# A change to a kernel

A Trainium2 kernel in raw Bass. Each change is traced through the code before it is run; then its result is given, and at the end why.

## The inputs

From the reference program:

~~~python
D_MODEL = 1024
BATCH = 1
SEQ = 256
DEPTH = 2
HEAD_DIM = 64
HEADS_PER_GROUP = 8
DILATION_GROUPS = ((128, 1), (512, 4), (2048, 16))
N_GROUPS = len(DILATION_GROUPS)
N_ATTN_HEADS = N_GROUPS * HEADS_PER_GROUP
QKV_WIDTH = N_ATTN_HEADS * HEAD_DIM
ATTN_OUT = HEADS_PER_GROUP * HEAD_DIM
CONV_WIDTH = D_MODEL
CONV_K = 3
D_FF = ((8 * D_MODEL // 3) + 127) // 128 * 128
IN_WIDTH = 3 * QKV_WIDTH + 3 * CONV_WIDTH + 2 * D_MODEL
NUM_BUCKETS = 32
MAX_DISTANCE = 2048
BLOCK = 128
N_SUB = 3
EPS = 1e-6
NEG_INF = -1e30
DEPTH_2 = 1
CHUNK = 64
N_HEADS = 16
N_KV_HEADS = 4
WINDOW = 128
WINDOW_CHUNKS = WINDOW // CHUNK
N_BUCKETS = 32
MAX_DISTANCE_2 = 128
LRU_WIDTH = D_MODEL
LRU_BLOCKS = 16
LRU_BLOCK = LRU_WIDTH // LRU_BLOCKS
CONV_WIDTH_2 = 4
LRU_C = 8.0
D_FF_2 = 2816
RMS_EPS = 1e-6
Q_W = N_HEADS * HEAD_DIM
KV_W = N_KV_HEADS * HEAD_DIM
IN_W = Q_W + 2 * KV_W + 2 * LRU_WIDTH
N_BRANCHES = 2
NEG_INF_2 = -1e30
_drawn_inputs = setup_inputs
def setup_inputs(seed=0):
    out = dict(first_inputs(seed))
    for name, value in second_inputs(seed + 1).items():
        if name != "x":
            out[name + "_2"] = value
    return out
def setup_inputs(seed=0):
    import zlib
    import numpy as np
    out = dict(_drawn_inputs(seed))
    spreads = {}
    factors = {'rg_a_b_2': 4.374, 'attn_sinks_2': 8.0, 'ffn2_post_g_2': 3.552}
    for name, (base, spread) in spreads.items():
        noise = np.random.default_rng([zlib.crc32(name.encode()), seed]).standard_normal(out[name].shape)
        drawn = base * np.exp(spread * noise) if base else spread * noise
        out[name] = __import__('jax').numpy.asarray(drawn.astype(out[name].dtype))
    for name, factor in factors.items():
        out[name] = (out[name] * factor).astype(out[name].dtype)
    return out
~~~

## The kernel

This version passes the check below. Parts that the changes do not touch are left out, as marked.

~~~python
import itertools
import math
from contextlib import ExitStack
import concourse.bass as bass
from concourse import mybir
F32 = mybir.dt.float32
F32R = mybir.dt.float32r
ALU = mybir.AluOpType
ACT = mybir.ActivationFunctionType
AX = mybir.AxisListType.X
P = 128
T = 256
# ... lines 13 to 25 left out
BASE = [sum(UNITS[k] for k in STAGES[:s]) for s in range(len(STAGES))]
NORMS = len(STAGES)
STEPS = 16
SPREAD = ("c", "q", "g", "c", "q", "g", "c", "q", "g", "c", "ga", "g", "gc", "ga")
# ... lines 30 to 128 left out
def build(nc, a, out):
    ctx = ExitStack()
    with ctx:
        def sb(name, shape, dt=F32, where=None):
            return (where or ctx).enter_context(nc.sbuf_tensor(name, shape, dt))
        def sem(name):
            return ctx.enter_context(nc.semaphore(name))
# ... lines 136 to 155 left out
        ident = sb("ident", [P, P])
# ... lines 157 to 172 left out
            S = sb("S", [P, 2, 768], F32, r)
# ... lines 174 to 225 left out
        def gate_home2(kind, j):
            return f2 if kind == "gc" else f3 if j % 2 else f1
# ... lines 228 to 243 left out
        PA = ctx.enter_context(nc.psum_tensor("PA", [P, 1024], F32))
        PB = ctx.enter_context(nc.psum_tensor("PB", [P, 1024], F32))
        PC = ctx.enter_context(nc.psum_tensor("PC", [P, 2048], F32))
        prod = [PA[:, 0:512], PA[:, 512:1024], PC[:, 1536:2048]]
        both = [PA[:, :], PC[:, 0:1024], PC[:, 1024:2048]]
        MOD = PB[:, 512:528]
        SC = PC[:, 0:1024]
        PT = PB[:, 0:768]
        OB = PC[:, 1024:1280]
        OT = PC[:, 1280:1536]
        RA = PB[:, 512:1024]
        RX = PC[:, 1536:2048]
# ... lines 256 to 260 left out
        def pair(i):
            return PB if i % 2 else PA
# ... lines 263 to 271 left out
        hi_done, lo_done, unit_done = sem("hi_done"), sem("lo_done"), sem("unit_done")
# ... lines 273 to 283 left out
        v_done, qa_done, qk_done = sem("v_done"), sem("qa_done"), sem("qk_done")
# ... lines 285 to 289 left out
        sg_done, m32_done = sem("sg_done"), sem("m32_done")
# ... lines 291 to 318 left out
        TAIL1 = [("ga", 0), ("ga", 1), ("ya", 0), ("gc", 0), ("yc", 0), ("gc", 1), ("yc", 1),
                 ("ga", 2), ("ga", 3), ("ya", 1), ("gc", 2), ("yc", 2), ("gc", 3), ("yc", 3)]
        TAIL2 = [(k, j) for j in range(4) for k in ("ga", "gc", "ya", "yc")]
        TAIL2 = TAIL2[:2] + TAIL2[4:5] + TAIL2[2:4] + TAIL2[5:]
        def tail_banks(tail, wide):
            n, out_ = 0, []
            for kind, j in tail:
                if kind == "ya" and wide:
                    out_.append(PC[:, 0:1024])
# ... lines 328 to 350 left out
        def _(sp):
            def load(n, *srcs):
                if n >= 3:
                    sp.wait_ge(lo_done, n - 2)
                elif n == 1:
# ... lines 356 to 409 left out
            def mixer(s, l):
# ... lines 411 to 426 left out
                tail(s, TAIL_AT1, TAIL1,
                     {"ga": (win_v[l], 3 * QKV + 4 * D, UC), "ya": (wao_v[l], 0, 512),
                      "gc": (win_v[l], 3 * QKV + 3 * D, UC), "yc": (wco_v[l], 0, UC)}, wo_v[l], s + 1)
# ... lines 430 to 440 left out
            tail(7, TAIL_AT2 + 1, TAIL2[1:],
                 {"ga": (wgate2_v[0], D, UC), "ya": (wao2_v[0], 0, UC), "gc": (wgate2_v[0], 0, UC),
# ... lines 443 to 451 left out
        def _(gp):
            gp.memset(ident[:, :], 0.0).then_inc(const_done, 1)
# ... lines 454 to 461 left out
            gp.affine_select(out=ident[:, :], in_=ident[:, :], compare_op=ALU.not_equal, fill=1.0,
# ... lines 463 to 479 left out
            def load_bias(n, block_, free):
                gp.wait_ge(*free)
                if block_ == 1:
                    src = bass.AP(scr1.tensor, n * 384, [[1, P], [8 * 384, 3], [1, 256]])
# ... lines 484 to 486 left out
                src = bass.AP(scr2.tensor, 2 * n * 384, [[1, P], [384, 2], [1, 256]])
# ... lines 488 to 519 left out
        def _(act):
            A = nc.scalar.activation
            def split(n):
                act.wait_ge(raw_full[n % 3], RAW_FULL[n])
                if PREV[n] >= 0:
                    act.wait_ge(unit_done, finished(PREV[n]))
                A(parts_of(n)[0], raw[:, n % 3, :], ACT.Copy).then_inc(hi_done, 1)
            def after(n):
                act.wait_ge(unit_done, finished(n))
            def ones_wide():
                A(ones_w[:, :], ident[:, :], ACT.Identity, scale=0.0, bias=1.0).then_inc(ones_rdy, 1)
# ... lines 531 to 552 left out
            def post_of(s, t):
                return (("p", s, t), lambda h: PC[:, t * D + h * 512:t * D + (h + 1) * 512],
# ... lines 555 to 563 left out
            def apply(Aq, t, between=None):
# ... lines 565 to 571 left out
                def evict(c):
                    return A(ub[:, c, :], PC[:, t * D + c * P:t * D + (c + 1) * P], ACT.Identity,
# ... lines 574 to 597 left out
            def change(s, between, behind):
# ... lines 599 to 606 left out
                elif s == 5:
# ... lines 608 to 617 left out
                elif s == 6:
# ... lines 619 to 625 left out
                elif s == 7:
# ... lines 627 to 711 left out
            def tail(s, at, units, banks, to_gate, gbias, mH, m32, n0, per_chunk):
                b = BASE[s] + at
                for n, (kind, j) in enumerate(units):
# ... lines 715 to 722 left out
                    if kind in ("ga", "gc"):
                        dst = to_gate(kind, j)
                        if gbias is None:
                            A(dst[:, :], banks[n], ACT.Sigmoid).then_inc(sg_done, 1)
                        else:
                            for m in range(2):
                                c = gbias + (KC if kind == "ga" else 0) + 2 * j + m
                                i = A(dst[:, m * T:(m + 1) * T], banks[n][:, m * T:(m + 1) * T],
                                      ACT.Sigmoid, bias=vec[:, c:c + 1])
                            i.then_inc(sg_done, 1)
                    elif kind == "yc":
# ... lines 734 to 738 left out
                    elif kind != "yc":
# ... lines 740 to 750 left out
            A(cs[:, :], PA[:, 512:512 + KC], ACT.Silu).then_inc(cs_done, 1)
# ... lines 752 to 787 left out
            def mixer(s, l):
# ... lines 789 to 832 left out
                tail(s, TAIL_AT1, TAIL1, BANK1, lambda kind, j: gates[j] if kind == "ga" else f3, None,
# ... lines 834 to 865 left out
            after(b + 2)
            queries(0, prod[2])
            split(b + 5)
            def gate2(dst, kind, j, o):
                for m in range(2):
                    c = V_BG + (KC if kind == "ga" else 0) + 2 * j + m
                    i = A(dst[:, m * T:(m + 1) * T], o[:, m * T:(m + 1) * T], ACT.Sigmoid, bias=vec[:, c:c + 1])
                i.then_inc(sg_done, 1)
            def recurrent_gates(j):
                act.wait_ge(rg_mm, j + 1)
                if j:
                    act.wait_ge(lru_v, 6 * j - 1)
                for m in range(2):
                    c = 2 * j + m
                    A(ra[:, m * T:(m + 1) * T], RA[:, m * T:(m + 1) * T], ACT.Sigmoid,
                      bias=vec[:, V_BA + c:V_BA + c + 1])
                    g = A(ig[:, m * T:(m + 1) * T], RX[:, m * T:(m + 1) * T], ACT.Sigmoid,
                          bias=vec[:, V_BX + c:V_BX + c + 1])
                g.then_inc(lru_a, 1)
            def lru(j, stage):
                if stage == 0:
                    act.wait_ge(lru_v, 6 * j + 1)
                    A(lt, lw, ACT.Tanh, scale=-1.0)
                    A(ra, lw, ACT.Exp).then_inc(lru_a, 1)
                elif stage == 1:
                    act.wait_ge(lru_v, 6 * j + 3)
                    A(lt, lw, ACT.Sqrt).then_inc(lru_a, 1)
                else:
                    act.wait_ge(lru_v, 6 * j + 5)
                    A(cH[:, 2 * j:2 * j + 2, :].rearrange("p c t -> p (c t)"), lw, ACT.Copy).then_inc(cH_done, 1)
            def gelu(j):
                act.wait_ge(gc_done, j + 1)
                A(gl, gl, ACT.Gelu_apprx_tanh).then_inc(gl_done, 1)
            for hu in range(2 * len(SPREAD)):
                t, c, u = tick_of(hu), chunk_of(hu), hu // 2 - 1
                j, i = divmod(hu - 2, 6)
                if i == 4 and 0 <= j < 4:
                    after(b + 3 + u)
                    if j:
                        act.wait_ge(lru_v, 6 * j - 1)
                    A(gl, prod[(1, 0, 1, 0)[j]], ACT.Copy).then_inc(gc_done, 1)
                if t is not None:
                    tick(2, 32, 0, t, STEPS)
                if c is not None:
                    chunk_T(8 + c, c, oH2)
                if i == 5 and 0 <= j < 4:
                    gelu(j)
                if i == 3 and j >= 0:
# ... lines 914 to 920 stand in the diff
                if hu % 2 == 0 and u >= 0:
# ... lines 922 to 930 stand in the diff
                after(b + 16)
                gate2(f3, "ga", 1, prod[2])
                split(b + 19)
            tail(7, TAIL_AT2 + 3, TAIL2[3:], BANK2[3:], gate_home2, V_BG, mH2, m322, 8, last_chunks)
            change(7, wo_between(7), mixer_behind(8))
            ffn(8, 5)
            change(8, nothing, nothing)
        @block.vector
        def _(dve):
            V = nc.vector
            def split(n):
                dve.wait_ge(hi_done, n + 1)
                h, l = parts_of(n)
                V.tensor_tensor(l, raw[:, n % 3, :], h.bitcast(F32), ALU.subtract).then_inc(lo_done, 1)
            def low_part(n, half):
                h, l = parts_of(n)
                c = slice(half * 1024, (half + 1) * 1024)
                dve.wait_ge(hi_done, n + 1)
                i = V.tensor_tensor(l[:, c], raw[:, n % 3, c], h[:, c].bitcast(F32), ALU.subtract)
                if half:
                    i.then_inc(lo_done, 1)
                else:
                    i.then_inc(first_low, 1)
            def after(n):
                dve.wait_ge(unit_done, finished(n))
            def gate_low(p):
                dve.wait_ge(gate_h, p + 1)
                V.tensor_tensor(gate_lo, acc[:, 2 * D:3 * D], gate_hi.bitcast(F32), ALU.subtract).then_inc(gate_l, 1)
            def ada_unit(col, w, done):
                o = acc[:, col:col + UC]
                V.tensor_scalar(o, w[:, 0, :], cs[:, 0:1], None, ALU.mult)
                for k in range(1, KC):
                    dve.drain()
                    i = V.scalar_tensor_tensor(o, w[:, k, :], cs[:, k:k + 1], o, ALU.mult, ALU.add)
                i.then_inc(done, 1)
            def ada(unit):
                if unit is None:
                    return
                n = ada_no(*unit)
                if n in TWICE:
                    dve.wait_ge(ada_full2, (TWICE.index(n) + 1) * 16)
                    ada_unit(unit[1] * UC, ada_b, ada_used)
                else:
                    dve.wait_ge(raw_full[3], ada_full(n) * 16)
                    ada_unit(unit[1] * UC, raw[:, 3, :].rearrange("p (k f) -> p k f", k=KC), ada_used)
            def mods(p):
                l, s = divmod(p, 3)
                dve.wait_ge(mod_done, p + 1)
# ... lines 979 to 984 left out
            def gates_in(p):
                dve.wait_ge(gate_mm, p + 1)
                dve.wait_ge(gb_full, (p + 1) * 16)
                V.tensor_tensor(gate_b[:, 0:512], PB[:, 0:512], gate_b[:, 0:512], ALU.add)
                V.tensor_tensor(gate_b[:, 512:1024], PB[:, 512:1024], gate_b[:, 512:1024], ALU.add)\
# ... lines 990 to 998 left out
            def normed(Aq, t):
# ... lines 1000 to 1003 left out
                elif Aq == 1:
# ... lines 1005 to 1008 left out
            def apply(Aq, t):
# ... lines 1010 to 1012 left out
                for c in range(4, KC):
                    src = PC[:, t * D + c * P:t * D + (c + 1) * P]
# ... lines 1015 to 1030 left out
            def add_gated(s, t, halves=(0, 1)):
                for h in halves:
                    xh = x[:, t, h * 512:(h + 1) * 512]
                    d_ready(dve, s, t, h)
                    dve.drain()
                    V.tensor_tensor(f1[:, :], PC[:, t * D + h * 512:t * D + (h + 1) * 512],
                                    gate_b[:, h * 512:(h + 1) * 512], ALU.mult)
                    dve.drain()
                    V.scalar_tensor_tensor(xh, f1[:, :], 1.0 if STAGES[s] == "mix1" else 0.5, xh,
                                           ALU.mult, ALU.add).then_inc(x_done, 1)
            def final_norm(t):
                rs = recip(("f", 5, t))
                if t == 0:
                    dve.wait_ge(fin_full, 16)
                for h in range(2):
                    xh = x[:, t, h * 512:(h + 1) * 512]
                    V.scalar_tensor_tensor(xh, xh, rs, final_b[:, h * 512:(h + 1) * 512], ALU.mult, ALU.mult)\
                        .then_inc(x_done, 1)
            def post_gained(s, t):
                if t == 0:
                    dve.wait_ge(gb_full, (s + 1) * 16)
                for h, f in enumerate((f1, f3)):
                    dve.wait_ge(sq_done, squared(s, t, h))
                    V.tensor_tensor(f[:, :], PC[:, t * D + h * 512:t * D + (h + 1) * 512],
                                    gate_b[:, h * 512:(h + 1) * 512], ALU.mult)
            def post_added(s, t, between=None):
                rs = recip(("p", s, t))
                for h, f in enumerate((f1, f3)):
                    xh = x[:, t, h * 512:(h + 1) * 512]
                    V.scalar_tensor_tensor(xh, f[:, :], rs, xh, ALU.mult, ALU.add).then_inc(x_done, 1)
                    if h == 0 and between is not None:
                        between()
            def add_postnorm(s, t):
                dve.drain()
                post_gained(s, t)
                post_added(s, t)
            def change(s, early, midway, between, behind):
                Aq = s + 1
                if s < 5:
                    add_gated(s, 0)
                    midway()
                    normed(Aq, 0)
                    between()
                    mods(Aq)
                    lows(Aq, 0, (0,))
                    add_gated(s, 1, (0,))
                    lows(Aq, 0, (1,))
                    add_gated(s, 1, (1,))
                    lows(Aq, 0, (2, 3))
                    normed(Aq, 1)
                    apply(Aq, 1)
# ... lines 1082 to 1089 stand in the diff
                    add_gated(s, 1, (1,))
                    lows(Aq, 0, (2,))
                    low_part(BASE[s + 1] + 1, 0)
                    lows(Aq, 0, (3,))
                    low_part(BASE[s + 1] + 1, 1)
                    final_norm(1)
                    apply(Aq, 1)
                    behind()
                    split(BASE[s + 1] + 3)
                    recip(("n", Aq, 0))
                    recip(("n", Aq, 1))
                elif s == 6:
                    early()
                    add_postnorm(s, 0)
                    normed(Aq, 0)
                    dve.drain()
                    post_gained(s, 1)
                    post_added(s, 1, lambda: lows(Aq, 0, (0,)))
                    lows(Aq, 0, (1, 2, 3))
                    normed(Aq, 1)
                    apply(Aq, 1)
                elif s == 7:
                    add_postnorm(s, 0)
                    split(BASE[s + 1])
                    apply(Aq, 0)
                    split(BASE[s + 1] + 1)
                    add_postnorm(s, 1)
                    apply(Aq, 1)
                    behind()
                    split(BASE[s + 1] + 3)
                    recip(("n", Aq, 0))
                    recip(("n", Aq, 1))
                else:
                    early()
                    for t in range(2):
                        add_postnorm(s, t)
                if s < 5 or s == 6:
                    behind()
            def ffn(s, fo, first=None):
                b = BASE[s]
                mid, end = ffn_ada(s)
                def mult(i, t):
                    dve.wait_ge(sil_done, (fo * NG + i) * 2 + t + 1)
                    gate, value = sg[:, t, :], pair(i)[:, t * 512 + UC:(t + 1) * 512]
                    if s - 1 in BARE:
                        E = STAT[("n", s, t)]
                        V.scalar_tensor_tensor(hs[:, t, :], value, rstd[:, E:E + 1], gate, ALU.mult, ALU.mult)\
                            .then_inc(h32_done, 1)
# ... lines 1138 to 1182 left out
            def tick(blk, st0, s0, k, buse, n=4):
                if k < n:
# ... lines 1185 to 1190 left out
                    elif s % 2 == 0:
# ... lines 1192 to 1233 left out
            def tail(s, at, units, banks, to_gate, mH, mL, m32, ya, wide, n0, sg0, per_chunk, ada_):
                sgn = sg0
                b = BASE[s] + at
                for n, (kind, j) in enumerate(units):
# ... lines 1238 to 1242 left out
                    if kind in ("ga", "gc"):
                        sgn = sgn + 1
                    elif kind == "ya":
                        dve.wait_ge(sg_done, sgn)
                        if wide:
                            for e in range(2):
                                V.tensor_tensor(ya[:, e * 512:(e + 1) * 512], banks[n][:, e * 512:(e + 1) * 512],
                                                to_gate("ga", e)[:, :], ALU.mult)
                        else:
                            V.tensor_tensor(ya[:, :], banks[n], to_gate("ga", j)[:, :], ALU.mult)
                    else:
                        dve.wait_ge(sg_done, sgn)
                        V.tensor_tensor(m32[:, :], banks[n], to_gate("gc", j)[:, :], ALU.mult)
# ... lines 1256 to 1269 left out
            for n, u in enumerate((0, 2, 4, 5, 7)):
                if n == 2:
                    dve.wait_ge(rowsT, 1)
                    V.tensor_copy(vec[:, :], PA[:, 0:384]).then_inc(vec_done, 1)
# ... lines 1274 to 1290 left out
            def small_terms():
                dve.wait_ge(lines_mm, 1)
                for g in range(4):
                    V.tensor_copy(lines[0:(16 if g == 3 else 8), g, :], PC[0:(16 if g == 3 else 8), g * 512:g * 512 + 384])
# ... lines 1295 to 1310 left out
            def mixer(s, l):
                b = BASE[s]
                V.tensor_copy(cwl[:, :], vec[:, l * 24 + V_CONV:l * 24 + V_CONV + 24])
                for n in range(18):
                    if n == 12:
                        gates_in(s)
                    if n >= 6:
                        dve.wait_ge(qa_done, l * 12 + n - 5)
                        o = (k1 if n % 2 else q1)[:, (n - 6) // 2 * 2:(n - 6) // 2 * 2 + 2, :]
                        V.tensor_tensor(o, both[n % 3].rearrange("p (c e t) -> p c e t", c=2, e=2)[:, :, 0, :], o,
                                        ALU.add).then_inc(qk_done, 1)
# ... lines 1322 to 1374 left out
                tail(s, TAIL_AT1, TAIL1, BANK1, lambda kind, j: gates[j] if kind == "ga" else f3,
# ... lines 1376 to 1378 left out
            def ffn_change(s, late, behind):
# ... lines 1380 to 1387 left out
                elif s == 6:
# ... lines 1389 to 1413 left out
            def lru(j, stage):
                if stage == 0:
                    dve.wait_ge(lru_a, 3 * j + 1)
                    for m in range(2):
                        i = V.tensor_scalar(lw[:, m * T:(m + 1) * T], ra[:, m * T:(m + 1) * T],
                                            lamk[:, 0, 2 * j + m:2 * j + m + 1], None, ALU.mult)
                    i.then_inc(lru_v, 1)
                    V.tensor_tensor(ig, ig, xc, ALU.mult).then_inc(lru_v, 1)
                elif stage == 1:
                    dve.wait_ge(lru_a, 3 * j + 2)
                    V.tensor_tensor(lw, ra, ra, ALU.mult)
                    dve.drain()
                    V.scalar_tensor_tensor(lw, lw, 1.0, lt, ALU.add, ALU.mult).then_inc(lru_v, 1)
                elif stage == 2:
                    dve.wait_ge(lru_a, 3 * j + 3)
                    V.tensor_tensor(lt, lt, ig, ALU.mult).then_inc(lru_v, 1)
                    dve.drain()
                    for m in range(2):
                        V.tensor_tensor_scan(lw[:, m * T:(m + 1) * T], ra[:, m * T:(m + 1) * T],
                                             lt[:, m * T:(m + 1) * T], 0.0, ALU.mult, ALU.add)
                    dve.drain()
                    dve.wait_ge(gl_done, j + 1)
                    V.tensor_tensor(lw, lw, gl, ALU.mult).then_inc(lru_v, 1)
                else:
                    dve.wait_ge(cH_done, 8 + j + 1)
                    V.tensor_tensor(cL[:, 2 * j:2 * j + 2, :].rearrange("p c t -> p (c t)"), lw,
                                    cH[:, 2 * j:2 * j + 2, :].rearrange("p c t -> p (c t)").bitcast(F32),
                                    ALU.subtract).then_inc(lru_v, 1)
            def conv2(j, c):
                after(b + 3 + 3 * j)
                V.tensor_copy(cpad[:, :, 4:], prod[1 - j % 2].rearrange("p (c t) -> p c t", c=2)).then_inc(cp_done, 1)
                if c is not None:
                    chunk_T(8 + c, c, oH2, oL2)
                dve.drain()
                for m in range(2):
                    c = 2 * j + m
                    V.tensor_scalar(xc[:, m * T:(m + 1) * T], cpad[:, m, 1:1 + T],
                                    vec[:, V_CONV2 + c:V_CONV2 + c + 1], vec[:, V_CONVB2 + c:V_CONVB2 + c + 1],
                                    ALU.mult, ALU.add)
                taps2(j, (1,))
            def taps2(j, taps):
                for tap in taps:
                    dve.drain()
                    for m in range(2):
                        c = V_CONV2 + 8 * tap + 2 * j + m
                        i = V.scalar_tensor_tensor(xc[:, m * T:(m + 1) * T], cpad[:, m, 1 + tap:1 + tap + T],
                                                   vec[:, c:c + 1], xc[:, m * T:(m + 1) * T], ALU.mult, ALU.add)
                if taps[-1] == 3:
                    i.then_inc(xc_done, 1)
            for hu in range(2 * len(SPREAD)):
                t, c, u = tick_of(hu), chunk_of(hu), (hu - 3) // 2
                j, i = divmod(hu - 2, 6)
                if t is not None:
                    tick(2, 32, 0, t, 8, STEPS)
                if i == 0 and 0 <= j < 4:
                    conv2(j, c)
                if i == 1 and 0 <= j < 4:
                    taps2(j, (2, 3))
                if i == 4 and 1 <= j < 4:
                    lru(j - 1, 3)
                    dve.drain()
                if i == 4 and 0 <= j < 4:
                    lru(j, 0)
                if i == 5 and 0 <= j < 4:
                    lru(j, 1)
                if i == 2 and 1 <= j < 4 or i == 1 and j == 4:
                    lru(j - 1, 2)
                if i == 0 and j == 4 and c is not None:
                    chunk_T(8 + c, c, oH2, oL2)
                if hu % 2 == 1 and u >= 0:
                    split(b + 6 + u)
# ... lines 1485 to 1492 stand in the diff
            ffn_change(8, ffn(8, 5), nothing)
        @block.tensor
        def _(pe):
            MM = nc.tensor.matmul
            def arrive(n):
                pe.wait_ge(lo_done, n + 1)
            def mm3(o, n, c0, w, xh, xl, first, last):
                wh, wl = parts_of(n)
                MM(o, wh[:, c0:c0 + w], xl, start=first, stop=False, skip_group_check=True)
                MM(o, wl[:, c0:c0 + w], xh, start=False, stop=False, skip_group_check=True)
                return MM(o, wh[:, c0:c0 + w], xh, start=False, stop=last, skip_group_check=True)
            def tok3(o, n, c0, w, xh, xl, first, last):
                wh, wl = parts_of(n)
                MM(o, xl, wh[:, c0:c0 + w], start=first, stop=False, skip_group_check=True)
                MM(o, xh, wl[:, c0:c0 + w], start=False, stop=False, skip_group_check=True)
                return MM(o, xh, wh[:, c0:c0 + w], start=False, stop=last, skip_group_check=True)
            def need(Aq, t, k):
                pe.wait_ge(nl_done, Aq * 8 + t * 4 + k // 2 + 1)
            def tile_of(v, k, t):
                return v[:, k, t * P:(t + 1) * P]
            def half(n, o, m, xh, xl, nk=KC, cw=UC):
                for kk in range(nk):
                    i = mm3(o[:, m * T:(m + 1) * T], n, kk * cw + m * P, P, xh[:, kk, :], xl[:, kk, :],
                            kk == 0, kk == nk - 1)
                return i
            def unit(n, o, xh, xl, nk=KC, cw=UC):
                arrive(n)
                for m in range(cw // P):
                    i = half(n, o, m, xh, xl, nk, cw)
                i.then_inc(unit_done, 1)
            def unit_both(n, o):
                arrive(n)
                wh, wl = parts_of(n)
                for m in range(2):
                    for kk in range(KC):
                        c = slice(kk * UC + m * P, kk * UC + (m + 1) * P)
                        MM(o[:, m * 512:(m + 1) * 512].rearrange("p (e t) -> p e t", e=2), wh[:, c], nn[:, :, kk, :],
                           start=kk == 0, stop=False, skip_group_check=True)
                        i = MM(o[:, m * 512:m * 512 + T], wl[:, c], nh[:, kk, :], start=False, stop=kk == KC - 1,
                               skip_group_check=True)
                i.then_inc(unit_done, 1)
            def wide(n, o, kh, t, first, last, Aq=None, mid=None):
                halves = n in HALVED
                if halves:
                    pe.wait_ge(first_low, HALVED.index(n) + 1)
                else:
                    arrive(n)
                for e in range(2):
# ... lines 1541 to 1551 left out
            def mods(p, part):
                pe.wait_ge(ada_used, ada_no(p, 7) + 1)
                for c in range(4 * part, 4 * part + 4):
                    i = MM(MOD[:, c:c + 1], acc[:, c * P:(c + 1) * P], ones[:, 0:1], start=True, stop=True)
                if part == 3:
                    i.then_inc(mod_done, 1)
            def gate_sums(p):
                pe.wait_ge(gate_l, p + 1)
                pe.wait_ge(ones_rdy, (p + 1) // 3 + 1)
                for h in range(2):
                    o, c = PB[:, h * 512:(h + 1) * 512], slice(h * 512, (h + 1) * 512)
                    MM(o, ones_w[:, :], gate_lo[:, c], start=True, stop=False, skip_group_check=True)
                    i = MM(o, ones_w[:, :], gate_hi[:, c], start=False, stop=True, skip_group_check=True)
                i.then_inc(gate_mm, 1)
            def turn_x(Aq, t):
                bare = Aq - 1 in BARE
                src = x[:, t, :] if bare else norm_tiles(Aq)[0]
                for h in range(2):
# ... lines 1570 to 1573 left out
                    for c in range(4 * h, 4 * h + 4):
                        i = nc.tensor.transpose(PC[:, t * D + c * P:t * D + (c + 1) * P], src[:, c * P:(c + 1) * P],
                                                ident[:, :])
                    i.then_inc(tn_done, 1)
            def ffn(s, fo, first=None):
                b = BASE[s]
                def up(i, kh, t, Aq=None, mid=None):
# ... lines 1581 to 1584 left out
                    elif kh:
                        m.then_inc(gu0_done, 1)
                def turn_h(i, t):
                    pe.wait_ge(h32_done, (fo * NG + i) * 2 + t + 1)
                    for f in range(2):
                        m = nc.tensor.transpose(turned(i)[:, t, f], hs[:, t, f * P:(f + 1) * P], ident[:, :])
                    m.then_inc(hT_done, 1)
                def down(i, t, h):
# ... lines 1593 to 1595 left out
                    for f in range(2):
                        m = tok3(PC[:, t * D + h * 512:t * D + (h + 1) * 512], n, f * D + h * 512, 512,
# ... lines 1598 to 1600 left out
                    elif i == NG - 1:
# ... lines 1602 to 1643 left out
            def tick(blk, st0, s0, k, v, taken=None, n=4):
                if k < n:
# ... lines 1646 to 1649 left out
                    for g, (qt, qc, p0, kt, kc, _) in enumerate(parts(blk, s)):
                        c0 = g * w if blk == 1 else g * 512 + 256 - w
                        i = MM(SC[:, c0:c0 + w], qt[p0:p0 + HD, qc, (s % 2) * P:(s % 2 + 1) * P],
                               kt[p0:p0 + HD, kc, 0:w], start=True, stop=True, skip_group_check=True)
                    i.then_inc(sc_done, 1)
                if 1 <= k <= n:
# ... lines 1656 to 1660 left out
                    for b in range(len(parts(blk, s)) * nb):
                        c0 = b * P if blk == 1 else b // nb * (width(s) + 1) + b % nb * P
                        i = nc.tensor.transpose(PT[:, b * P:(b + 1) * P], S[:, s % 2, c0:c0 + P], ident[:, :])
                    i.then_inc(t_done, 1)
                if 2 <= k:
# ... lines 1666 to 1673 left out
                    for g in range(len(ps)):
                        for kb in range(nb):
                            lone = blk == 2
                            c0 = (s % 2) * P + (g * HD if lone else 0)
                            i = MM(OB[:, c0:c0 + HD], pT[:, (g * nb + kb) * P:(g * nb + kb + 1) * P],
                                   v[:, kb, ps[g][5]:ps[g][5] + HD],
                                   start=(kb == 0 and (lone or g == 0)),
                                   stop=(kb == nb - 1 and (lone or g == len(ps) - 1)), skip_group_check=True)
                    i.then_inc(av_done, 1)
            def chunk_T(n, ring, o_need):
                pe.wait_ge(o_done, o_need)
                if n is not None:
                    pe.wait_ge(ol_done, n)
                for t in range(2):
                    i = nc.tensor.transpose(OT[:, t * P:(t + 1) * P], otok[:, ring, t, :], ident[:, :])
                i.then_inc(ot_done, 1)
            def tail(s, at, units, banks, oH, oL, wide_, first_unit, nka, taken, first_yc=None):
                for n, (kind, j) in enumerate(units):
                    k = BASE[s] + at + n
                    if n == 0:
                        first_unit(k, banks[n])
                    elif kind in ("ga", "gc"):
                        unit(k, banks[n], nh, nl)
                    elif kind == "ya":
                        pe.wait_ge(ol_done, taken)
                        unit(k, banks[n], oH, oL, nk=nka, cw=512 if wide_ else UC)
                    elif j == 0 and first_yc is not None:
                        first_yc(k, banks[n])
                    else:
                        unit(k, banks[n], cH, cL)
            def out_proj(s, mH, mL, n0):
                b = BASE[s] + UNITS[STAGES[s]] - 4
                def part(j, t):
                    arrive(b + j)
                    pe.wait_ge(mL_done, n0 + j + 1)
                    for h in range(2):
                        for kk in range(2):
                            m = tok3(PC[:, t * D + h * 512:t * D + (h + 1) * 512], b + j, kk * D + h * 512, 512,
                                     tile_of(mH, 2 * j + kk, t), tile_of(mL, 2 * j + kk, t),
                                     j == 0 and kk == 0, j == 3 and kk == 1)
                        if j == 3 and (t, h) != (1, 1):
                            m.then_inc(d_done, 1)
                    if t:
                        m.then_inc(unit_done, 1)
                for j in range(4):
                    part(j, 0)
                pe.wait_ge(m32_done, n0 + 4)
                if s < 5:
                    mods(s + 1, 0)
                for j in range(3):
                    part(j, 1)
                    if s < 5:
                        mods(s + 1, j + 1)
                    if j == (1 if s == 7 else 2):
                        turn_x(s + 1, 0)
                part(3, 1)
# ... lines 1730 to 1735 stand in the diff
                for r in range(3):
                    i = nc.tensor.transpose(PA[:, r * P:(r + 1) * P], rows[:, r, :], ident[:, :])
                i.then_inc(rowsT, 1)
            def ada_cols_of(u):
                w = first_ada(u)
                pe.wait_ge(raw_full[u] if u < 4 else ada_in[u - 4], 16)
                for f in range(2):
                    for k in range(KC):
                        i = MM(MOD[:, 2 * u + f:2 * u + f + 1], w[:, k, f * P:(f + 1) * P], cs[:, k:k + 1],
                               start=k == 0, stop=k == KC - 1, skip_group_check=True)
                i.then_inc(ada_p, 1)
            for n, u in enumerate((0, 2, 4, 5, 7)):
                if n == 0:
# ... lines 1749 to 1763 stand in the diff
                    MM(PC[0:8, g * 512:g * 512 + 384], relt1[:, g * 8:(g + 1) * 8], oneh1[:, g * 384:(g + 1) * 384],
                       start=True, stop=True)
                MM(PC[0:16, 1536:1920], relt2[:, :], oneh2[:, :], start=True, stop=True).then_inc(lines_mm, 1)
            def mixer(s, l):
                b = BASE[s]
                def value(n, t, Aq=None, mid=None):
                    m = wide(b + n, pair(1 - n // 2 % 2)[:, t * 512:(t + 1) * 512], n % 2, t, n % 2 == 0, n % 2 == 1,
                             Aq, mid)
                    if t:
                        m.then_inc(unit_done, 1)
                value(0, 0, s)
                value(1, 0, s, lambda: turn_x(s, 1))
                value(0, 1, s)
                value(1, 1, s)
                for n in range(2, 6):
                    if n == 4:
                        pe.wait_ge(v_done, l * 3 + 1)
                    value(n, 0)
                    value(n, 1)
                for n in range(12):
                    if n == 0:
                        pe.wait_ge(v_done, l * 3 + 2)
                    unit_both(b + 6 + n, both[n % 3])
                    if n == 5:
                        pe.wait_ge(v_done, l * 3 + 3)
                        gate_sums(s)
                st0 = l * STEPS
                pe.wait_ge(gate_rdy, s + 1)
                for j in range(4):
                    c = b + 18 + 3 * j
                    for u in range(3):
                        arrive(c + u)
# ... lines 1796 to 1803 stand in the diff
                def first_unit(k, o):
                    unit(k, o, nh, nl)
                    chunk_T(l * 4 + 3, 1, st0 + 16)
                tail(s, TAIL_AT1, TAIL1, BANK1, oH1, oL1, True, first_unit, 4, l * 4 + 4)
                out_proj(s, mH1, mL1, l * 4)
            for l in range(DEPTH):
                ffn(3 * l, 2 * l, None if l else bias_lines)
                mixer(3 * l + 1, l)
                ffn(3 * l + 2, 2 * l + 1)
            ffn(6, 4)
            b = BASE[7]
            def values2(t, Aq):
                arrive(b)
                for k in range(KC):
                    need(Aq, t, k)
# ... lines 1819 to 1824 stand in the diff
            unit(b + 1, prod[1], nh, nl)
            unit(b + 2, prod[2], nh, nl)
            def bank_free(u):
                if u == 0:
                    pe.wait_ge(kq_done, 1)
                elif u == 13:
                    pe.wait_ge(lru_a, 3 * 3 + 1)
                elif SPREAD[u - 2] == "c":
                    pe.wait_ge(cp_done, (u - 2) // 3 + 1)
                elif SPREAD[u - 2] == "q":
                    pe.wait_ge(kq_done, (u - 2) // 3 + 3)
                elif SPREAD[u - 2] == "g":
                    pe.wait_ge(gc_done, (u - 2) // 3 + 1)
                else:
                    pe.wait_ge(sg_done, 17)
            for hu in range(2 * len(SPREAD)):
                u, m = divmod(hu, 2)
                t, c, k, o = tick_of(hu), chunk_of(hu), b + 3 + u, prod[(u + 1) % 2 if u < 13 else 2]
                if m == 0:
                    arrive(k)
                    if u != 1:
                        bank_free(u)
                for kk in range(KC):
                    if kk == KC // 2 and c is not None:
                        chunk_T(8 + c if c else None, c % 2, 32 + 2 * c + 2)
                    i = mm3(o[:, m * T:(m + 1) * T], k, kk * UC + m * P, P, nh[:, kk, :], nl[:, kk, :],
                            kk == 0, kk == KC - 1)
                if m == 1:
                    i.then_inc(unit_done, 1)
                if t is not None:
                    if t == 0:
                        pe.wait_ge(ks_done, 1)
                    if t < STEPS and t % 4 == 0:
                        pe.wait_ge(kq_done, 2 + t // 4)
                    tick(2, 32, 0, t, v2, 8 + t // 2 - 1 if t % 2 == 0 and t >= 4 else None, STEPS)
                for j in range(4):
                    if hu == CONV_AT[j] + 2:
                        if j == 0:
                            pe.wait_ge(wrg_full, 4 * 16)
                        pe.wait_ge(xc_done, j + 1)
                        for e in range(2):
                            MM(RA[:, e * T:(e + 1) * T], wrg[:, 0, 2 * j + e, :], xc[:, e * T:(e + 1) * T],
                               start=True, stop=True, skip_group_check=True)
                            g = MM(RX[:, e * T:(e + 1) * T], wrg[:, 1, 2 * j + e, :], xc[:, e * T:(e + 1) * T],
                                   start=True, stop=True, skip_group_check=True)
# ... lines 1870 to 1875 stand in the diff
                for m in range(2):
                    for kk in range(KC):
                        if m == 0 and kk == 6:
                            pe.wait_ge(lru_v, 6 * 4)
                        i = mm3(o[:, m * T:(m + 1) * T], k, kk * UC + m * P, P, cH[:, kk, :], cL[:, kk, :],
                                kk == 0, kk == KC - 1)
                i.then_inc(unit_done, 1)
            tail(7, TAIL_AT2 + 3, TAIL2[3:], BANK2[3:], oH2, oL2, False, first_unit, KC, 16, first_recurrent)
            out_proj(7, mH2, mL2, 8)
            ffn(8, 5)
def _bias_tables(np):
    def bucket1(dist):
        d = np.maximum(dist, 1).astype(np.float32)
        large = 16 + (np.log(d / 16) / np.log(2048 / 16) * 16).astype(np.int32)
        return np.where(dist < 16, dist, np.minimum(large, 31))
    m = np.arange(384)
    one1 = np.zeros((33, 3, 384), np.float32)
    for g, (window, dil) in enumerate(((128, 1), (512, 4), (2048, 16))):
        d = m - 127
        ok = (d >= 0) & (d <= window) & (d % dil == 0)
        b = bucket1(np.maximum(d, 0))
        one1[b[ok], g, m[ok]] = 1.0
        one1[32, g, ~ok] = NEG
    one2 = np.zeros((32, 384), np.float32)
    rel = 127 - m
    starts = [0, 1, 2, 3, 4, 5, 6, 7, 8, 12, 16, 23, 32, 46, 64, 91]
    b = np.searchsorted(starts, np.abs(rel), side="right") - 1 + np.where(rel > 0, 16, 0)
    one2[b, m] = 1.0
    return one1.reshape(33, 3 * 384), one2
def kernel(**inputs):
    import numpy as np
    import concourse.bacc as bacc
    from concourse.bass_utils import run_bass_kernel_spmd as run
    nc = bacc.Bacc("TRN2", target_bir_lowering=False, num_devices=1)
    one1, one2 = _bias_tables(np)
    arrays, args = {}, {}
    for name, value in [*inputs.items(), ("onehot_1", one1), ("onehot_2", one2)]:
        v = np.ascontiguousarray(value)
        arrays[f"in_{name}"] = v
        args[name] = nc.dram_tensor(f"in_{name}", v.shape, F32, kind="ExternalInput").ap()
    out = nc.dram_tensor("out_y", (T, D), F32, kind="ExternalOutput").ap()
    build(nc, args, out)
    r = run(nc, [arrays], core_ids=[0])
    return r.results[0]["out_y"].reshape(1, T, D)
~~~

## The check

Each version is built for the chip and then run in the instruction-level simulator with its race detector on. The run must end, and the outputs must be finite and agree with the reference within bounds. A version can fail by a data race, a semaphore race, a deadlock, NaN or inf, wrong values, a read of memory that it has not written, or a refusal by the build. The simulator fills memory that was never written with NaN and refuses most reads of bytes that still belong to an earlier tile.

## Change 1, to the kernel above

~~~diff
--- before.py
+++ after.py
@@ -914,7 +914,7 @@
                     recurrent_gates(j)
                 if i == 3 and 1 <= j < 4:
                     lru(j - 1, 2)
-                if i == 0 and j >= 1:
+                if i == 0 and 1 <= j < 4:
                     lru(j - 1, 1)
                 if i == 4 and 0 <= j < 4:
                     lru(j, 0)
@@ -922,9 +922,11 @@
                     after(b + 3 + u)
                     if SPREAD[u] == "q":
                         queries(u // 3 + 1, prod[(u + 1) % 2])
-                    elif SPREAD[u] in ("ga", "gc"):
+                    split(b + 6 + u)
+                    if i == 0 and j == 4:
+                        lru(j - 1, 1)
+                    if SPREAD[u] in ("ga", "gc"):
                         gate2(f1 if SPREAD[u] == "ga" else f2, SPREAD[u], 0, prod[1])
-                    split(b + 6 + u)
                 if i == 1 and j == 4:
                     lru(j - 1, 2)
             def last_chunks():
@@ -1082,8 +1084,8 @@
                 elif s == 5:
                     add_gated(s, 0)
                     midway()
+                    split(BASE[s + 1])
                     final_norm(0)
-                    split(BASE[s + 1])
                     lows(Aq, 0, (0,))
                     add_gated(s, 1, (0,))
                     lows(Aq, 0, (1,))
@@ -1485,8 +1487,8 @@
                 if i == 3 and c is not None:
                     chunk_T(8 + c, c, oH2, oL2)
             def last_chunks():
+                lru(3, 3)
                 split(b + 19)
-                lru(3, 3)
             tail(7, TAIL_AT2 + 3, TAIL2[3:], BANK2[3:], gate_home2, mH2, mL2, m322, ya2, False, 8, 19, last_chunks,
                  None)
             wo_change(7, lambda: split(BASE[8] + 2))
@@ -1730,6 +1732,12 @@
             pe.wait_ge(const_done, 8)
             pe.wait_ge(c_full, 16)
             MM(PA[:, 512:512 + KC], crow[:, :], ident[0:KC, 0:KC], start=True, stop=True).then_inc(c_turned, 1)
+            wide_ident = bass.AP(ident[:, :].tensor, ident[:, :].offset, [ident[:, :].ap[0], [0, 4], [1, P]])
+            def warm(n, bank):
+                for _ in range(n):
+                    MM(bank.rearrange("p (e q) -> p e q", e=4), ident[:, :], wide_ident, start=True, stop=True,
+                       skip_group_check=True)
+            warm(4, PC[:, 1024:1536])
             pe.wait_ge(cs_done, 1)
             def rows_turned():
                 pe.wait_ge(in_full, 18 * 16)
@@ -1749,15 +1757,22 @@
                     ada_cols_of(1)
                     rows_turned()
                 if n == 1:
+                    warm(3, PC[:, 1024:1536])
                     ada_cols_of(3)
+                if n == 2:
+                    warm(1, PC[:, 1024:1536])
                 if n == 3:
                     turn_x(0, 0)
                     ada_cols_of(6)
+                    warm(1, PC[:, 1024:1536])
+                if n == 4:
+                    warm(1, PC[:, 1024:1536])
                 pe.wait_ge(ada_d, n + 1)
                 for c in (2 * u, 2 * u + 1):
                     i = MM(MOD[:, c:c + 1], acc[:, c * P:(c + 1) * P], ones[:, 0:1], start=True, stop=True)
             i.then_inc(mod_done, 1)
             turn_x(0, 1)
+            warm(1, PA[:, 512:1024])
             def bias_lines():
                 pe.wait_ge(rel_full, 4 * 16)
                 for g in range(3):
@@ -1796,8 +1811,8 @@
                         half(c + u, prod[u], 0, nh, nl)
                         if u == 0 and j:
                             chunk_T(l * 4 + j - 1 if j > 1 else None, (j - 1) % 2, st0 + 4 * j)
-                        if j == 0 and u == 0:
-                            pe.wait_ge(qk_done, 12 * (l + 1))
+                        if j == 0 and u < 2:
+                            pe.wait_ge(qk_done, 12 * l + 11 + u)
                         tick(1, st0, 4 * j, 2 * u, v1, l * 4 + j if j else None)
                         half(c + u, prod[u], 1, nh, nl).then_inc(unit_done, 1)
                         tick(1, st0, 4 * j, 2 * u + 1, v1)
@@ -1819,6 +1834,7 @@
                     m = tok3(prod[0][:, t * UC:(t + 1) * UC], b, k * UC, UC, tile_of(nh, k, t), tile_of(nl, k, t),
                              k == 0, k == KC - 1)
                 return m
+            warm(2, PB[:, 0:512])
             values2(0, 7)
             turn_x(7, 1)
             values2(1, 7).then_inc(unit_done, 1)
@@ -1870,6 +1886,7 @@
                         g.then_inc(rg_mm, 1)
             def first_unit(k, o):
                 pe.wait_ge(ol_done, 16)
+                pe.wait_ge(sg_done, 18)
                 unit(k, o, oH2, oL2)
             def first_recurrent(k, o):
                 arrive(k)
~~~

### Trace

1. The hunks in order.
 - ACT loop, `lru(j - 1, 1)`: restricted to `1 <= j < 4`; the j == 4 call moves into the even-hu block, after `split(b + 6 + u)` and before `gate2`. Touches lt, lw, lru_a, hi_done, sg_done.
 - DVE `change`, s == 5: `split(BASE[s + 1])` before `final_norm(0)`. Touches lo_done, x_done.
 - DVE `last_chunks`: `lru(3, 3)` before `split(b + 19)`. Touches cL, lru_v, lo_done.
 - PE prologue: `wide_ident` and `warm` defined; warm(4) on PC[:, 1024:1536], then warms between the ada products, one on PA[:, 512:1024] after `turn_x(0, 1)`.
 - PE mixer: the `qk_done` wait splits into two, for u = 0 and 1.
 - PE before `values2`: warm(2) on PB[:, 0:512].
 - PE tail-2 `first_unit`: an extra `sg_done >= 18` wait.

2. ACT order at i == 0, j == 4: hu - 2 = 24, so hu = 26, u = 12, SPREAD[12] = "gc". Formerly lru(3,1), then `after(b + 15)`, gate2, split(b + 18). Now after(b + 15), split(b + 18), lru(3,1), gate2. Is lru(3,1) still issued exactly once? For j == 4, i == 0 only hu = 26 fits, it is even and u = 12 >= 0, so yes. For "q" units, queries then split is unchanged. For "ga" (u = 10, hu = 22) split(b + 16) now precedes gate2.

3. Can the delayed lru(3,1) form a cycle? It waits `lru_v >= 21`, raised by DVE lru(3,1) at hu = 25. Its lru_a becomes 12, which DVE stage 2 awaits (`3 * j + 3` = 12) at hu = 27. ACT now first needs unit b + 15 complete. PE unit u = 12 is hu 24 and 25; its bank_free is SPREAD[10] = "ga", `sg_done >= 17`, met by the gate2 at hu = 22. Nothing there needs lru_a 12. PE unit 13 waits `lru_a >= 10`, which is stage 0 of j = 3: `3 * 3 + 1`, already issued at ACT hu = 24 (i = 4, j = 3). Split(b + 18) on ACT needs raw_full and unit_done of PREV; PREV's table is left out. It was previously issued after gate2 with no dependency on lru, so only unit waits and raw loads matter, and PE has no wait on lru_a 12 before the tail. The loop closes without a cycle.

4. Split before gate2 at u = 10: split(b + 16) might wait for a unit needing sg_done 17. b + 16 is unit u = 13. PE units 11 and earlier: bank_free(12) needs sg_done 17, so unit b + 15 comes after gate2. If PREV of b + 16 were b + 15 or later this would lock, but raw is a three-slot ring and the passing code calls `after(b + 13)` at this point; parts_of's ring is left out. At u = 12, split(b + 18) precedes gate2 #18. Which units need 18? Unit 13 waits lru_a, and first_unit, now at k = BASE + TAIL_AT2 + 3, waits sg_done 18. Split(b + 18) would need a PREV at or past that unit to lock. In the tail the ACT calls split(b + 19) after unit b + 16, and the loop's split(b + 6 + u) follows unit b + 3 + u, a lead of three. PREV at lead three or more is at most b + 15, already awaited. For u = 10, PREV is at most b + 13, also awaited. That pattern closes both.

5. First_unit's new wait: banks. With u = 12 and u = 13, `o = prod[1]` and prod[2]; "gc" reads prod[1], second gate. BANK2's first tail bank is not printed. sg_done before the stage: two mixers give 8 each, 16; "ga" 17, "gc" 18. gate2 number 18 happens in ACT hu = 26 after lru(3,1), itself resting on DVE hu = 25. PE enters first_unit after hu = 27, having issued all ticks. DVE lru(3,1) at hu 25 needs lru_a 11, ACT lru(3,0) needs lru_v 19, DVE stage 0, lru_a 10, rg_mm 4, PE's gates at CONV_AT[3] + 2, earlier than the tail. The wait is reachable, and it restores the order that the reordered gate2 loosened.

6. DVE s == 5: split(BASE[6]) waits hi_done, writes a weight part; final_norm(0) scales x[:, 0] and raises x_done. ACT must issue its split for BASE[6] without x_done from final_norm(0). The printed ACT change at s == 5 is cut. Does ACT issue the hi split behind a wait for final_norm's x_done? At s == 7 DVE the analogous order is add_postnorm, split, apply. The deciding lines are left out. add_gated(5, 0) and midway still precede both, and the recip in final_norm needs ACT's squares either way.

7. DVE last_chunks: lru(3,3) waits `cH_done >= 12`, increments lru_v to 24. ACT lru stage 2 waits `lru_v >= 23`, which DVE stage 2 supplies at i == 1, j == 4, hu = 27, and ACT issues its lru(3,2) at hu 27 too, before the tail. It does not depend on split(b + 19). PE first_recurrent's `lru_v >= 24` is met sooner. ACT's split(b + 19) comes in last_chunks, after unit b + 16, independent of lru_v 24. No cycle. Is the read of lw after its write drained? cH_done is raised by an ACT copy of lw that itself waited on lru_v 23, so lw is complete.

8. Warm operand: `ident[:, :].ap[0]`, [0, 4], [1, P]: 128 partitions, 4 × 128 = 512 columns; step 0 inside a partition is a read repeat. Output is one 512-fp32 bank split as (e q). Both F32 and no fp32 downcast. ident was written by gpsimd: memset and affine_select, both preceding the PE wait `const_done >= 8`. The preceding MM already reads ident[0:KC, 0:KC], so const_done 8 covers it if it counts the affine_select; the transposes of rows use the full 128 × 128 with only that wait, so it does.

9. Warm banks. PC[:, 1024:1536] is PC's third bank. turn_x(0,0) writes PC[:, 0:1024]; turn_x(0,1) writes PC[:, 1024:2048] on PE afterwards, in queue order, with transposes that overwrite. Who else reads the third bank before then? apply(0, 1) comes after tn_done. The warms at n = 3 and 4 precede turn_x(0,1). MOD is PB bank 1, rows PA bank 0, cs input PA bank 1. None of these share the third PC bank. Without the warms, any other engine's read of it before turn_x would be of nothing written.

10. warm(1, PA[:, 512:1024]): ACT read `PA[:, 512:512 + KC]` for Silu, raising cs_done; PE waited `cs_done >= 1`. That closes reading. vec copy reads PA[:, 0:384], bank 0, a different bank. The next user of PA bank 1 is ffn up on PE, with start=True expected.

11. warm(2, PB[:, 0:512]) before values2. PB bank 0 in ffn 6 holds pair products of odd groups, read by ACT silu and DVE mult. PE waits h32_done for each group before turning and `down`; h32_done follows mult's read of value and of sg, which follows the silu read of gate. All groups are turned before ffn ends, so both readers are done. PB bank 0 is also PT and `turned(i)` may live there; its home is left out. The hT copy must have finished before down reads it on PE, so its PSUM read is ordered too. Between ffn 6 and stage 7, are mods(7) read from MOD? That is bank 1. Gate sums write PB bank 0 only for s in mixers.

12. qk wait: units n = 0..11 each raise qk_done by 1, in order n, DVE even n into q1, odd into k1. Old: 12(l + 1) before the first tick. New: u = 0 waits 12l + 11, u = 1 waits 12l + 12. n = 10 is q1 chunks 4:6, n = 11 is k1 chunks 4:6 (`(n - 6) // 2 * 2` in DVE numbering n - 6 = 11 → 10, sliced o chunk [10 // 2 ...]: with DVE n = 17, 11 // 2 * 2 = 10, so twelve chunks, k1[10:12]). Correction: twelve chunks each, 24 heads at two per chunk, group g in chunks 4g..4g+3.

13. Which chunks do ticks 0 and 1 read? tick(1, st0, 0, 0) and the second with k = 1 both run between u = 0's wait and u = 1's. Each step s takes three parts, one per group; chunk 11 belongs to the last heads, 22 and 23. Step s = 0 and 1 should read heads in pair 0: chunks 0, 4, 8; 16 steps are 8 heads × 2 halves. So the missing chunk 11 is first needed at head 6. The PSUM side remains: both[n % 3] for n = 11 is both[2] = PC[:, 1024:2048]. SC = PC[:, 0:1024] = both[1], last used by n = 10, qk_done 12l + 11 closes it. PT is PB. OB = PC[:, 1024:1280], in both[2], is written only for `2 <= k`, at u = 1 tick k = 2, after the wait for 12l + 12.

14. prod: u = 0 writes PA[:, 0:512], u = 1 writes PA[:, 512:1024], both[0], n = 9. u = 1's wait stands after half(c + 1, prod[1], 0), unaffected. u = 2 is prod[2] = PC[:, 1536:2048], after the wait. The second tick's score rows for groups 0 to 2 at w 256: columns 0:768 in SC, banks 0 and 1 only. Other semaphores in tick lines 1646-1649 are left out.

15. Weighing. Every added PE write closes on a printed wait; the reorderings free waits rather than add cycles. The residue is the unseen PREV, ACT's s == 5 order and BANK2. The riskiest new access is the score write into SC while DVE may still read both[2]; `qk_done, 12 * l + 11` plus the bank split closes it. The forecast is a pass.

Verdict before the run: it passes the check (chance of passing: 80 in 100).

### Result

The version passed the check. It also gave the right result on a Trainium2 chip.

## Why change 1 passed

A near version failed with a data race:

~~~text
PsumBankConflict: PSUM bank conflict (core 0): PE WRITE(PA) and the earlier Activation READ(PA) both use PSUM bank 1, partitions 0-31, and nothing orders them: the earlier instruction is Activation instruction #1001 and engine PE is only synchronized with Activation instructions through #999.
Prior Instruction I-3405 : ACT Activation out=[dt.float32@f2_set+256:[[512, 128], [1, 256]]] in=[dt.float32@PA_set+768:[[1024, 128], [1, 256]], dt.float32@vec_set+369:[[384, 128], [1, 1]], 1, 0] func=ActivationFunctionType.Sigmoid  update:S[sg_done]++1
[cut]
~~~

From that version to this one:

~~~diff
--- before.py
+++ after.py
@@ -1887,4 +1887,5 @@
             def first_unit(k, o):
                 pe.wait_ge(ol_done, 16)
+                pe.wait_ge(sg_done, 18)
                 unit(k, o, oH2, oL2)
             def first_recurrent(k, o):
~~~

The easiest break is PA bank 1. `gate2(f1 if SPREAD[u] == "ga" else f2, SPREAD[u], 0, prod[1])` at u = 12 reads `PA[:, 512:1024]` on ACT. Previously `split(b + 6 + u)` followed it, so a PE wait on `lo_done` for b + 18, fed by DVE after ACT's `hi_done`, also covered those reads. The Sqrt of `lru(3, 1)` already stood ahead of `gate2`; the change puts `split(b + 18)` ahead of both, so that chain stops short of the reads.

The near version's message shows the gap. I-3405 reads PA+768 into f2 with `sg_done`++, so it is the second half of this gate2. It is #1001; PE was synchronized only through #999, likely the Sqrt, which DVE awaits before its own split. The PE instruction is cut; likely it is unit b + 18, `first_recurrent`, in PA bank 1, since BANK2 is left out.

`pe.wait_ge(sg_done, 18)` in `first_unit` closes it. The two mixers give 16, u = 10 gives 17, and u = 12's second sigmoid gives 18. PE's queue then holds every later tail write behind that read. The deciding rule comes from the message and the Trainium skill's PSUM page: two engines on one bank and quadrant must be ordered.

The trace in hindsight. The forecast was right. Step 5 decided it: its count of 18 and "it restores the order that the reordered gate2 loosened" are right, but it did not name the lost chain from split to `lo_done`, nor the later tail unit that writes `prod[1]` again. Steps 3 and 4 tested the moved split for deadlock only. Step 3 is also wrong that `lru_a >= 10` is stage 0 of j = 3 at ACT hu = 24: `recurrent_gates(3)` raises it at hu = 23, and stage 0 raises 11; the wait is met all the same.

Step 15 is false in "Every added PE write closes on a printed wait": step 9 closed the warms on PC by the lack of an earlier reader. Its riskiest access, the scores in SC, is not the one the near version's run exposed.

Step 11 is false in "Gate sums write PB bank 0 only for s in mixers": `gates_in(1)` waits `gate_mm >= 2` and its mixer calls `gate_sums` once, so a left-out line outside the mixers calls it too. Step 13 names only chunk 11 as missing: DVE n = 17 writes `k1[:, 10:12]`, so chunk 10 is missing as well, and by step 12's layout it is needed from head 4, still after the second wait.

Steps 4, 5, 6, 10, 11 and 13 rest partly on left-out lines: PREV, BANK2, ACT's s == 5 order, the next PA user, `turned` and `parts`. The pass settles those doubts for this build.

To carry over. When an engine's signalling instruction is moved ahead of a PSUM read, check which later matmul relied on that signal to cover the read, and whether another wait, here on `sg_done`, now covers it.
